# Two-layer network with gated linear attention, convolution, latent attention and experts

A Trainium2 kernel in raw Bass, and a series of changes to it. Each change is traced through the code, then its result is given.

The kernel runs L = 2 layers over a prompt and a sample of 128 tokens each: modulated normalisation, three mixers (gated linear attention, a convolution and latent attention) and 32 gated experts. Each engine has its own instruction stream with a loop over the layers, and order between engines comes from semaphores, most of them wrapped in `Signal`, whose `at(layer, k)` asks for `layer * per + k`. The sync engine streams weights through a ring of six slots. In the expert phase the scalar engine makes `hi`, the vector engine makes `lo`, Pool applies the gate, and the tensor engine alternates `up` and `down`, with the layer's output summed in banks 0 to 3. `hi` and `lo` hold one expert's weights per matrix, so each overwrite has to wait for the `used` count of the previous expert.

## The inputs

The reference program's inputs, by name, type and shape:

~~~text
x_prompt: float32 [1, 128, 1024]
x_sample: float32 [1, 128, 1024]
cache_ckv: float32 [1, 2, 128, 128]
cache_krope: float32 [1, 2, 128, 32]
state_gla_fwd: float32 [1, 2, 4, 64, 64]
state_gla_bwd: float32 [1, 2, 4, 64, 64]
c: float32 [1, 1024]
c_ctx: float32 [1024]
ada_w: float32 [2, 1024, 6144]
ada_b: float32 [2, 6144]
norm1_w: float32 [2, 1024]
norm2_w: float32 [2, 1024]
w_in: float32 [2, 1024, 1984]
gla_wg_f: float32 [2, 16, 256]
gla_bg_f: float32 [2, 256]
gla_wg_b: float32 [2, 16, 256]
gla_bg_b: float32 [2, 256]
gla_norm_w: float32 [2, 256]
conv_w: float32 [2, 31, 256]
conv_b: float32 [2, 256]
conv_ln_w: float32 [2, 256]
conv_ln_b: float32 [2, 256]
mla_qnorm_w: float32 [2, 256]
mla_wuq: float32 [2, 256, 768]
mla_kvnorm_w: float32 [2, 128]
mla_wukv: float32 [2, 128, 1024]
w_out: float32 [2, 1024, 1024]
moe_wg: float32 [2, 1024, 4]
moe_bg: float32 [2, 4]
moe_we: float32 [2, 1024, 32]
moe_be: float32 [2, 32]
moe_w1: float32 [2, 32, 1024, 256]
moe_w3: float32 [2, 32, 1024, 256]
moe_w2: float32 [2, 32, 256, 1024]
final_norm_w: float32 [1024]
~~~

## The kernel

This version passes the check below. Parts that the changes do not touch are left out, as marked.

~~~python
from contextlib import ExitStack
import concourse.bass as bass
import numpy as np
from concourse import mybir
F32 = mybir.dt.float32
F32R = mybir.dt.float32r
BF16 = mybir.dt.bfloat16
ALU = mybir.AluOpType
ACT = mybir.ActivationFunctionType
AX_X = mybir.AxisListType.X
P = 128
D = 1024
KT = D // P
L = 2
NS = 2
N = 128
T = NS * N
EPS = 1e-6
HEADS_G, DK = 4, 64
PAIRS = HEADS_G // 2
RANK = 16
TAU = 16.0
BLK = 32
NB = N // BLK
CLAMP = 80.0
CONV_K, CONV_W = 31, 256
PAD = CONV_K // 2
HEADS_M, NOPE, ROPE, VD = 8, 64, 32, 64
QK = NOPE + ROPE
Q_RANK, KV_RANK = 256, 128
KEYS = 3 * N
NG, EG = 4, 8
NE = NG * EG
FF = 256
GRID_W, THETA = 64, 10000.0
# ... lines 36 to 38 left out
W_Q, W_K, W_V, W_G, W_GF, W_A, W_B, W_CQ, W_CKV, W_KR = 0, 256, 512, 768, 1024, 1056, 1312, 1568, 1824, 1952
WIN = [[(W_CKV, 160), (W_GF, 32)], [(W_A, 256)], [(W_B, 256)], [(W_CQ, 256)],
       [(W_Q, 256)], [(W_K, 256)], [(W_V, 256)], [(W_G, 256)]]
U_CKV, U_A, U_B, U_CQ, U_Q, U_K, U_V, U_G = range(8)
ADA_UNITS, WIN_UNITS, WOUT_UNITS = 24, 8, 4
PRE = ADA_UNITS + WIN_UNITS + WOUT_UNITS
RING = 6
assert PRE % RING == 0
PER_SLOT = PRE // RING + NE // 2
ACT_STEPS, DVE_STEPS = 6, 73
# ... lines 49 to 70 left out
                c[NOPE + r, C_SIN:C_SIN + P] = np.sin(ang)
    for col, n in ((C_T8, EG), (C_T4, NG)):
        e = np.arange(n)
        c[:, col:col + n * n] = (e[None, :] < e[:, None]).astype(np.float32).reshape(1, n * n)
    return c
class Chain:
    def __init__(self, engine, signal):
        self.engine, self.signal, self.layer, self.n = engine, signal, 0, 0
    def start(self, layer):
        self.layer, self.n = layer, 0
    def link(self, instruction):
        self.n += 1
        instruction.then_inc(self.signal.sem, 1)
        self.engine.wait_ge(*self.signal.at(self.layer, self.n))
class Signal:
    def __init__(self, sem, per):
        self.sem, self.per = sem, per
    def at(self, layer, k):
        assert not isinstance(k, int) or 0 <= k <= self.per
        return self.sem, layer * self.per + k
def build(nc, a, o):
    ctx = ExitStack()
    with ctx:
        def sb(name, shape, dt=F32, scope=ctx):
            return scope.enter_context(nc.sbuf_tensor(name, shape, dt))
        def sem(name):
            return ctx.enter_context(nc.semaphore(name))
        def signal(name, per=1):
            return Signal(sem(name), per)
        gate_dram = nc.dram_tensor("gate_scratch", (L, NE, T), F32).ap()
# ... lines 101 to 126 left out
            def ms(name, shape):
                return sb(name, shape, F32, mx)
# ... lines 129 to 181 left out
        B = [ctx.enter_context(nc.psum_tensor(f"bank{i}", [P, 512], F32)) for i in range(8)]
# ... lines 183 to 194 left out
        gate_stored = signal("gate_stored", 16)
        out_stored = signal("out_stored", 6 * 16)
        y_stored = sem("y_stored")
        unit_done = signal("unit_done", PRE)
        hi_ready = [signal(f"hi_w{m}", NE) for m in "132"]
        lo_ready = [signal(f"lo_w{m}", NE) for m in "132"]
        used = [signal(f"used_w{m}", NE) for m in "132"]
        act_chain = signal("act_chain", ACT_STEPS)
        dve_chain = signal("dve_chain", DVE_STEPS)
        spare = sem("spare")
        init_done = sem("init_done")
        cond_ready = sem("cond_ready")
        condT_psum = sem("condT_psum")
# ... lines 208 to 287 left out
        cmean_psum = signal("cmean_psum")
        zc_ready = signal("zc_ready")
        zsq_ready = signal("zsq_ready")
        cvar_psum = signal("cvar_psum")
        zstd_ready = signal("zstd_ready")
        zn_ready = signal("zn_ready")
        conv_mixed = signal("conv_mixed", 2)
        lg_psum = signal("lg_psum")
        dif_ready = signal("dif_ready", 2)
        rexp_ready = signal("rexp_ready", 2)
        gate_ready = signal("gate_ready")
        gT_psum = signal("gT_psum")
        gT_ready = signal("gT_ready")
# ... lines 301 to 306 left out
        lhid_ready = signal("lhid_ready", NE)
        def held(eng):
            eng.sem_inc(spare, 1)
        block = ctx.enter_context(nc.Block())
        def ring_wait(eng, l, slot, k):
            eng.wait_ge(ring_landed[slot], (l * PER_SLOT + k) * 16)
        @block.sync
        def _(sp):
            sp.dma_start(cst[:, :], a["consts"]).then_inc(cst_landed, 16)
            for s, name in enumerate(("x_prompt", "x_sample")):
                sp.dma_start(hT[:, 4 * s:4 * s + 4, :].rearrange("p k t -> p (k t)"), a[name][0]).then_inc(x_landed, 16)
            sp.dma_start(cond[0:KT, :], a["c_ctx"].rearrange("(k p) -> k p", p=P)).then_inc(x_landed, 16)
            sp.dma_start(cond[KT:2 * KT, :], a["c"][0].rearrange("(k p) -> k p", p=P)).then_inc(x_landed, 16)
            def load(slot, k0, n, src):
                return sp.dma_start(ring[:, slot, :].rearrange("p (k n) -> p k n", n=256)[:, :, k0:k0 + n],
                                    src.rearrange("(k p) n -> p k n", p=P)).then_inc(ring_landed[slot], 16)
            with sp.Fori(0, L) as l:
                for m in range(3):
                    sp.wait_ge(*lo_ready[m].at(l, 0))
                for g in range(RING):
                    load(g, 0, 256, a["ada_w"][l, :, g * 256:(g + 1) * 256])
                with sp.Fori(1, ADA_UNITS // RING) as r:
                    for g in range(RING):
                        sp.wait_ge(unit_done.sem, l * PRE + r * RING + (g - RING + 1))
                        held(sp)
                        load(g, 0, 256, a["ada_w"][l, :, bass.ds(r * (RING * 256) + g * 256, 256)])
                for u, parts in enumerate(WIN):
                    g = ADA_UNITS + u
                    sp.wait_ge(*unit_done.at(l, g - RING + 1))
                    held(sp)
                    at = 0
                    for (c0, n), landed in zip(parts, (ring_landed[g % RING], gf_landed.sem)):
                        dst = ring[:, g % RING, :].rearrange("p (k n) -> p k n", n=256)[:, :, at:at + n]
                        sp.dma_start(dst, a["w_in"][l, :, c0:c0 + n].rearrange("(k p) n -> p k n", p=P)).then_inc(landed, 16)
                        at += n
                for u in range(WOUT_UNITS):
                    g = ADA_UNITS + WIN_UNITS + u
                    sp.wait_ge(*unit_done.at(l, g - RING + 1))
                    held(sp)
                    load(g % RING, 0, 256, a["w_out"][l, :, u * 256:(u + 1) * 256])
                def expert(m, e, par):
                    slot = 2 * m + par
                    if m == W2:
                        sp.dma_start(ring[:, slot, :].rearrange("p (m n) -> p m n", m=2),
                                     a["moe_w2"][l, e].rearrange("(m p) n -> p m n", p=P)).then_inc(ring_landed[slot], 16)
                    else:
                        load(slot, 0, 256, a["moe_w1" if m == W1 else "moe_w3"][l, e])
                for m, e in ((W1, 0), (W3, 0), (W1, 1), (W3, 1), (W2, 0)):
                    sp.wait_ge(*unit_done.at(l, PRE - RING + 2 * m + e + 1))
                    expert(m, e, e)
                for m, e in ((W1, 2), (W3, 2)):
                    sp.wait_ge(*lo_ready[m].at(l, e - 1))
                    expert(m, e, e % 2)
                sp.wait_ge(*unit_done.at(l, PRE))
                expert(W2, 1, 1)
                with sp.Fori(3, NE - 1, 2) as e:
                    for de in range(2):
                        for m, x in ((W1, de), (W3, de), (W2, de - 1)):
                            sp.wait_ge(lo_ready[m].sem, l * NE + e + (x - 1))
                            expert(m, e + x, (1 + x) % 2)
                for m, e in ((W1, 31), (W3, 31), (W2, 30), (W2, 31)):
                    sp.wait_ge(*lo_ready[m].at(l, e - 1))
                    expert(m, e, e % 2)
        @block.gpsimd
        def _(pool):
            pool.memset(glaw[:, :], 0.0).then_inc(init_done, 1)
            pool.memset(gfb[:, :], 1.0).then_inc(init_done, 1)
            pool.memset(zp[:, :, :, :], 0.0).then_inc(init_done, 1)
            pool.memset(epst[:, :], EPS).then_inc(init_done, 1)
            pool.memset(zero[:, :], 0.0).then_inc(init_done, 1)
            pool.wait_ge(init_done, 5)
            pool.wait_ge(cst_landed, 16)
            with pool.Fori(0, L) as l:
                pool.wait_ge(x_ready, l + 1)
                def rows(r0, n, src):
                    pool.dma_start(vecA[r0:r0 + n, :], src.rearrange("(r p) -> r p", p=P)).then_inc(vec_landed.sem, 16)
# ... lines 383 to 388 left out
                def par(dst, src):
                    pool.dma_start(dst, src).then_inc(par_landed.sem, 16)
# ... lines 391 to 403 left out
                par(wr[:, :, NG:NG + NE], a["moe_we"][l].rearrange("(k p) n -> p k n", p=P))
                par(rbias[:, 0:NG], a["moe_bg"][l].partition_broadcast(P))
                par(rbias[:, NG:NG + NE], a["moe_be"][l].partition_broadcast(P))
                pool.wait_ge(*kde_ready.at(l, 1))
                pool.tensor_tensor(kd[:, :, :, :], kd[:, :, :, :],
                                   kT[:, 0:1, :, :].broadcast_to([P, 2, PAIRS, N]), ALU.mult).then_inc(kd_ready.sem, 1)
                pool.wait_ge(*kd_ready.at(l, 1))
                pool.wait_ge(*qs_ready.at(l, 4))
                pool.tensor_tensor(rt[NOPE:QK, :, :], Qs[NOPE:QK, :, N:T],
                                   cst[NOPE:QK, C_COS:C_COS + N].unsqueeze(1).broadcast_to([ROPE, HEADS_M, N]),
                                   ALU.mult).then_inc(qcos_ready.sem, 1)
                pool.wait_ge(*qcos_ready.at(l, 1))
                pool.wait_ge(*kr_roped.at(l, 1))
                pool.wait_ge(*ctxT_copied.at(l, 2))
                held(pool)
                pool.tensor_copy(Ks[NOPE:QK, :, :], kr[NOPE:QK, :].unsqueeze(1).broadcast_to([ROPE, HEADS_M, KEYS])).then_inc(ks_rope.sem, 1)
                pool.wait_ge(*ks_rope.at(l, 1))
                pool.wait_ge(*gT_ready.at(l, 1))
                pool.dma_start(gate_dram[l], gT[:, :]).then_inc(gate_stored.sem, 16)
                pool.wait_ge(*gate_stored.at(l, 16))
                held(pool)
                def gate_load(e, par_):
                    pool.dma_start(gb[:, par_, :], gate_dram[l, e].partition_broadcast(P)).then_inc(gate_landed[par_].sem, 16)
                gate_load(0, 0)
                gate_load(1, 1)
                def gated_silu(e, e2, par_, last=False):
                    pool.wait_ge(gate_landed[par_].sem, l * (NE // 2 * 16) + e2 * 16 + 16)
                    pool.wait_ge(*silu_ready.at(l, e + 1))
                    pool.tensor_tensor(actg[:, par_, :].rearrange("p (m t) -> p m t", m=2),
                                       act1[:, par_, :].rearrange("p (m t) -> p m t", m=2),
                                       gb[:, par_:par_ + 1, :].broadcast_to([P, 2, T]), ALU.mult).then_inc(gated.sem, 1)
                    if not last:
                        pool.wait_ge(*gated.at(l, e + 1))
                        gate_load(e + 2, par_)
# ... lines 438 to 443 left out
        def _(act):
            chain = Chain(act, act_chain)
            def squares(l, which):
                for half in range(2):
                    k = slice(4 * half, 4 * half + 4)
                    act.activation(xn[:, k, :], xT[:, k, :], ACT.Square).then_inc(sq_ready.sem, 1)
            def root(l, which, bank):
                act.wait_ge(*ms_ready.at(l, which + 1))
                act.activation(std[:, :], bank[:, 0:T], ACT.Sqrt, scale=1.0 / D, bias=epst[:, 0:1]).then_inc(std_ready.sem, 1)
# ... lines 453 to 455 left out
            with act.Fori(0, L) as l:
# ... lines 457 to 493 left out
                act.wait_ge(*b_copied.at(l, 2))
                act.activation(qx[:, :, :, :], bS[:, :, PAIRS:2 * PAIRS, :], ACT.Exp).then_inc(qxe_ready.sem, 1)
                for d, last in ((0, N - 1), (1, 0)):
                    for r in range(PAIRS):
# ... lines 498 to 501 left out
                act.wait_ge(*dq_ready.at(l, 1))
                act.activation(qd[:, :, :, :], qd[:, :, :, :], ACT.Exp).then_inc(dqe_ready.sem, 1)
                for d in range(2):
                    act.wait_ge(*dk_ready.at(l, d + 1))
                    act.activation(kdec[:, d], kdec[:, d], ACT.Exp).then_inc(dke_ready.sem, 1)
                for b, bank in enumerate((3, 4, 6, 7)):
                    act.wait_ge(*q_psum.at(l, b + 1))
# ... lines 509 to 526 left out
                    act.wait_ge(*pv_psum.at(l, b + 1))
                    act.activation(mixT[:, 4 + 2 * b:6 + 2 * b, :].rearrange("p k t -> p (k t)"), B[2 * b][:, :], ACT.Copy).then_inc(mla_ready.sem, 1)
                act.wait_ge(*o_psum.at(l, 1))
                act.activation(u1[:, 0, :], B[4][:, :], ACT.Square).then_inc(osq_ready.sem, 1)
                act.wait_ge(*kdT_psum.at(l, 1))
                act.activation(kdS[:, :, :].rearrange("p c t -> p (c t)"), B[6][:, :], ACT.Copy).then_inc(kdS_ready.sem, 1)
                act.wait_ge(*out_stored.at(l, 0))
                act.wait_ge(*st_psum.at(l, 1))
                act.activation(s_out[:, :, :, :].rearrange("p d r v -> p (d r v)"), B[7][:, :], ACT.Copy).then_inc(st_ready.sem, 1)
                act.wait_ge(*cko_psum.at(l, 1))
                chain.link(act.activation(ckv_out[:, :], B[6][:, 0:KV_RANK], ACT.Copy))
                act.activation(kr_out[:, :], B[6][:, KV_RANK:KV_RANK + ROPE], ACT.Copy).then_inc(cko_ready.sem, 1)
                act.wait_ge(*zc_ready.at(l, 1))
                act.activation(sq_c[:, 0:2, :], zc[:, :, :], ACT.Square).then_inc(zsq_ready.sem, 1)
                act.wait_ge(*oms_psum.at(l, 1))
                act.activation(u1[:, 1, :], B[5][:, :], ACT.Sqrt, scale=1.0 / DK, bias=epst[:, 0:1]).then_inc(ostd_ready.sem, 1)
                act.wait_ge(*cvar_psum.at(l, 1))
                act.activation(std[:, :], B[1][:, T:2 * T], ACT.Sqrt, scale=1.0 / CONV_W, bias=epst[:, 0:1]).then_inc(zstd_ready.sem, 1)
                act.wait_ge(*st_ready.at(l, 1))
                for d, name in enumerate(("new_fwd", "new_bwd")):
                    for hh in range(2):
                        act.dma_start(o[name][0, l].rearrange("(r two) k v -> two k r v", two=2)[hh],
                                      s_out[DK * hh:DK * hh + DK, d, :, DK * hh:DK * hh + DK]).then_inc(out_stored.sem, 16)
                act.wait_ge(*cko_ready.at(l, 1))
                act.dma_start(o["new_ckv"][0, l], ckv_out[:, :]).then_inc(out_stored.sem, 16)
                act.dma_start(o["new_krope"][0, l], kr_out[:, :]).then_inc(out_stored.sem, 16)
                act.wait_ge(*zn_ready.at(l, 1))
                for m in range(2):
                    act.activation(mixT[:, 2 + m, :], zc[:, m, :], ACT.Silu, scale=parT[:, R_CW + m:R_CW + m + 1],
                                   bias=parT[:, R_CLB + m:R_CLB + m + 1]).then_inc(conv_mixed.sem, 1)
                act.wait_ge(*x_mid.at(l, 1))
                squares(l, 1)
                root(l, 1, B[4])
                def split_hi(m, e, par_, k):
                    ring_wait(act, l, 2 * m + par_, PRE // RING + k)
                    act.wait_ge(*used[m].at(l, e))
                    act.activation(hi[:, m, :], ring[:, 2 * m + par_, :], ACT.Copy).then_inc(hi_ready[m].sem, 1)
                split_hi(W1, 0, 0, 1)
                act.wait_ge(*h_ready.at(l, 2))
                act.activation(h_hi[:, :, :], hT[:, :, :], ACT.Copy).then_inc(hhi_ready.sem, 1)
                split_hi(W3, 0, 0, 1)
                for i, (src, n) in enumerate(((rv[:, 0], NG), (rv[:, 5], EG))):
                    act.wait_ge(*dif_ready.at(l, i + 1))
                    act.activation(src[:, :, 0:n], src[:, :, 0:n], ACT.Exp).then_inc(rexp_ready.sem, 1)
                def step(e, e2, par_):
                    nxt = 1 - par_
                    split_hi(W1, e + 1, nxt, e2 + 1 + par_)
                    act.wait_ge(*used[W1].at(l, e + 1))
                    act.activation(act1[:, par_, :], B[4 + par_][:, :], ACT.Silu).then_inc(silu_ready.sem, 1)
                    split_hi(W3, e + 1, nxt, e2 + 1 + par_)
                    act.wait_ge(*hid_ready.at(l, e + 1))
                    act.activation(hid_hi[:, par_, :], hid[:, par_, :], ACT.Copy).then_inc(hhid_ready.sem, 1)
                    split_hi(W2, e, par_, e2 + 1)
# ... lines 580 to 583 left out
                e = NE - 1
                act.wait_ge(*used[W1].at(l, e + 1))
                act.activation(act1[:, 1, :], B[5][:, :], ACT.Silu).then_inc(silu_ready.sem, 1)
                act.wait_ge(*hid_ready.at(l, e + 1))
                act.activation(hid_hi[:, 1, :], hid[:, 1, :], ACT.Copy).then_inc(hhid_ready.sem, 1)
                split_hi(W2, e, 1, NE // 2)
            assert chain.n == ACT_STEPS, chain.n
            act.wait_ge(x_ready, L + 1)
            squares(L, 0)
            root(L, 0, B[4])
            for b in range(4):
                act.wait_ge(yt_psum, b + 1)
                act.activation(xn[:, 2 * b:2 * b + 2, :].rearrange("p k t -> p (k t)"), B[b][:, :], ACT.Copy).then_inc(y_copied, 1)
            for s, name in enumerate(("y_prompt", "y_sample")):
                act.wait_ge(y_copied, 2 * s + 2)
                act.dma_start(o[name][0], xn[:, 4 * s:4 * s + 4, :].rearrange("p k t -> p (k t)")).then_inc(y_stored, 16)
            act.wait_ge(y_stored, 32)
            act.wait_ge(*out_stored.at(L, 0))
        @block.tensor
        def _(pe):
            def feature_sums(l, which, bank):
                for k in range(KT):
                    if k % 4 == 0:
                        pe.wait_ge(*sq_ready.at(l, 2 * which + k // 4 + 1))
                    ins = pe.matmul(bank[:, 0:T], ones, xn[:, k, :], start=(k == 0), stop=(k == KT - 1))
                ins.then_inc(ms_ready.sem, 1)
# ... lines 610 to 619 left out
            with pe.Fori(0, L) as l:
# ... lines 621 to 635 left out
                def unit(g):
                    ring_wait(pe, l, g % RING, g // RING + 1)
                    return ring[:, g % RING, :].rearrange("p (k n) -> p k n", n=256)
                def project(out, w, c0, n, x):
                    for k in range(KT):
                        ins = pe.matmul(out, w[:, k, c0:c0 + n], x[:, k, :], start=(k == 0), stop=(k == KT - 1))
                    return ins
                def feature_unit(g, bank, x):
                    w = unit(g)
                    project(bank[:, 0:T], w, 0, P, x)
                    project(bank[:, T:2 * T], w, P, P, x).then_inc(unit_done.sem, 1)
# ... lines 647 to 675 left out
                rot = cst[NOPE:QK, C_ROT:C_ROT + ROPE]
                pe.matmul(B[5][NOPE:QK, 2 * N:3 * N], rot, kr[NOPE:QK, 2 * N:3 * N], start=True, stop=True).then_inc(rot_psum.sem, 1)
                pe.wait_ge(*csq_ready.at(l, 1))
                pe.wait_ge(*ckv_copied.at(l, 1))
# ... lines 680 to 699 left out
                                            cqn[:, m, :], start=(m == 0), stop=(m == 1))
                    ins.then_inc(q_psum.sem, 1)
                pe.wait_ge(*kr_roped.at(l, 1))
                pe.wait_ge(*ctxT_copied.at(l, 2))
                for b, bank in enumerate((1, 5)):
                    pe.wait_ge(*qs_ready.at(l, 2 * b + 2))
                    held(pe)
                    pe.matmul(B[bank][NOPE:QK, :], rot, Qs[NOPE:QK, 4 * b:4 * b + 4, N:T], start=True, stop=True).then_inc(rot_psum.sem, 1)
                for h in range(HEADS_M):
                    if h < 4:
                        pe.wait_ge(*qs_ready.at(l, h + 1))
                    else:
                        pe.wait_ge(*ks_ready.at(l, h - 3))
                    pe.matmul(B[(3, 4, 6, 7)[h % 4]][0:NOPE, 0:KEYS], wukv[:, h, 0:NOPE], ckvn[:, :], start=True, stop=True).then_inc(k_psum.sem, 1)
                pe.wait_ge(*q_roped.at(l, 1))
                pe.wait_ge(*ks_ready.at(l, 5))
                for kb, bank in enumerate((1, 5, 3)):
                    pe.matmul(B[bank][:, :].rearrange("p (h n) -> p h n", n=VD), ckvn[:, kb * N:kb * N + N], wukv[:, :, NOPE:NOPE + VD],
                              start=True, stop=True).then_inc(v_psum.sem, 1)
                def gla_scores(d):
                    if d == 0:
                        pe.wait_ge(*b_copied.at(l, 2))
                    for hh in range(2):
                        if d == 1:
                            pe.wait_ge(*att_ready.at(l, hh + 1))
                        for c in range(NS * PAIRS):
                            for blk in range(NB):
                                c0 = c * N + blk * BLK
                                ins = pe.matmul(B[2 * hh][:, c0:c0 + BLK], kdec[DK * hh:DK * hh + DK, d, c, blk, :],
                                                qd[DK * hh:DK * hh + DK, d, c, blk * BLK:(blk + 1) * BLK],
                                                start=True, stop=True)
                        ins.then_inc(att_psum.sem, 1)
                pe.wait_ge(*qd_ready.at(l, 1))
                pe.wait_ge(*kt_ready.at(l, 1))
                gla_scores(0)
                pe.wait_ge(*ks_ready.at(l, 8))
                pe.wait_ge(*ks_rope.at(l, 1))
                for b, bank in enumerate((4, 6)):
                    for h in range(4 * b, 4 * b + 4):
# ... lines 739 to 749 left out
                for j, bank in enumerate((4, 6, 7, 1, 5, 3)):
                    for i in range(4):
                        ins = pe.transpose(B[bank][:, i * N:i * N + N], pr[:, 4 * j + i, :], ident)
                    ins.then_inc(prT_psum.sem, 1)
                pe.wait_ge(*att_ready.at(l, 4))
                pe.wait_ge(*prT_ready.at(l, 6))
                for r in range(HEADS_M // 2):
# ... lines 757 to 767 left out
                for r in range(PAIRS):
                    for s in range(NS):
                        for hh in range(2):
                            rows = slice(DK * hh, DK * hh + DK)
                            out = B[4][rows, r * T + s * N:r * T + s * N + N]
                            h = 2 * r + hh
                            for d in range(2):
                                ins = pe.matmul(out, vS[:, s, h * DK:(h + 1) * DK], att[:, d, hh * 4 + s * PAIRS + r, :],
                                                start=(d == 0), stop=(s == 0 and d == 1))
                            if s == 1:
                                for d in range(2):
                                    ins = pe.matmul(out, s0[rows, d, r, :], qx[rows, d, r, :], start=False, stop=(d == 1))
                ins.then_inc(o_psum.sem, 1)
                pe.wait_ge(*kd_ready.at(l, 1))
                for d in range(2):
                    for r in range(PAIRS):
# ... lines 784 to 798 left out
                pe.wait_ge(*osq_ready.at(l, 1))
                pe.matmul(B[5][:, :], blk64, u1[:, 0, :], start=True, stop=True).then_inc(oms_psum.sem, 1)
                pe.wait_ge(*zsq_ready.at(l, 1))
                for m in range(2):
# ... lines 803 to 805 left out
                pe.wait_ge(*gla_ready.at(l, 1))
                pe.wait_ge(*conv_mixed.at(l, 2))
                for u in range(WOUT_UNITS):
                    feature_unit(ADA_UNITS + WIN_UNITS + u, B[u], mixT)
                feature_sums(l, 1, B[4])
                pe.wait_ge(*h_ready.at(l, 2))
                for s in range(NS):
                    for k in range(KT):
                        ins = pe.matmul(B[5][:, s * (NG + NE):(s + 1) * (NG + NE)], hT[:, k, s * N:s * N + N], wr[:, k, :],
                                        start=(k == 0), stop=(k == KT - 1))
                ins.then_inc(lg_psum.sem, 1)
                for b in range(4):
                    pe.matmul(B[b][:, :], zero[:, 0:P], zero[:, :], start=True, stop=False, skip_group_check=True)
                def passes(out, m, tiles, x_hi, x_lo, start, stop):
                    n = len(tiles)
                    for i, (c0, x) in enumerate(tiles):
                        for j, (w, v) in enumerate(((hi, x_hi), (hi, x_lo), (lo, x_hi))):
                            ins = pe.matmul(out, w[:, m, c0:c0 + P], x(v), start=(start and i == 0 and j == 0),
                                            stop=(stop and i == n - 1 and j == 2), skip_group_check=not start)
                    return ins
                def up(m, e, bank):
                    pe.wait_ge(*lo_ready[m].at(l, e + 1))
                    for f in range(2):
                        ins = passes(bank[:, f * T:f * T + T], m,
                                     [(k * 256 + f * P, lambda v, k=k: v[:, k, :]) for k in range(KT)],
                                     h_hi, h_lo, True, True)
                    ins.then_inc(used[m].sem, 1)
                def down(e, par_):
                    pe.wait_ge(*lo_ready[W2].at(l, e + 1))
                    pe.wait_ge(*lhid_ready.at(l, e + 1))
                    for k in range(KT):
                        ins = passes(B[k // 2][:, (k % 2) * T:(k % 2) * T + T], W2,
                                     [(m * D + k * P, lambda v, m=m: v[:, par_, m * T:m * T + T]) for m in range(2)],
                                     hid_hi, hid_lo, False, False)
                    ins.then_inc(used[W2].sem, 1)
                pe.wait_ge(*hlo_ready.at(l, 1))
                up(W1, 0, B[4])
                pe.wait_ge(*cko_ready.at(l, 1))
                up(W3, 0, B[6])
                pe.wait_ge(*gate_ready.at(l, 1))
                for s in range(NS):
                    ins = pe.transpose(B[7][0:NE, s * N:s * N + N], gate[:, s, :, :].rearrange("p g e -> p (g e)"), ident)
                ins.then_inc(gT_psum.sem, 1)
                pe.wait_ge(*gT_ready.at(l, 1))
                held(pe)
                def step(e, par_, first=False):
                    nxt = 1 - par_
                    if not first:
                        pe.wait_ge(*silu_ready.at(l, e))
                    up(W1, e + 1, B[4 + nxt])
                    if not first:
                        pe.wait_ge(*hid_ready.at(l, e))
                    up(W3, e + 1, B[6 + nxt])
                    down(e, par_)
                with pe.Fori(0, NE // 2 - 1) as e2:
                    for par_ in range(2):
                        step(e2 * 2 + par_, par_)
                step(NE - 2, 0)
# ... lines 864 to 874 left out
        def _(dve):
            chain = Chain(dve, dve_chain)
            link = chain.link
            def normalise(l, which):
                dve.wait_ge(*std_ready.at(l, which + 1))
                link(dve.reciprocal(rstd[:, :], std[:, :]))
                link(dve.tensor_tensor(xn[:, :, :], xT[:, :, :], rstd[:, :].unsqueeze(1).broadcast_to([P, KT, T]), ALU.mult))
            def modulate(which):
                for k in range(KT):
                    for s in range(NS):
                        ins = dve.tensor_scalar(hT[:, k, s * N:s * N + N], xn[:, k, s * N:s * N + N],
                                                amp[:, which, k, s:s + 1], modT[:, 24 * which + k, s:s + 1], ALU.mult, ALU.add)
                ins.then_inc(h_ready.sem, 1)
            def gated_residual(l, which):
                for k in range(KT):
                    if which == 0 and k % 2 == 0:
                        dve.wait_ge(*unit_done.at(l, ADA_UNITS + WIN_UNITS + k // 2 + 1))
                    for s in range(NS):
                        ins = dve.scalar_tensor_tensor(xT[:, k, s * N:s * N + N], B[k // 2][:, (k % 2) * T + s * N:(k % 2) * T + s * N + N],
                                                       modT[:, 24 * which + 16 + k, s:s + 1], xT[:, k, s * N:s * N + N], ALU.mult, ALU.add)
                return ins
# ... lines 896 to 904 left out
            with dve.Fori(0, L) as l:
# ... lines 906 to 935 left out
                def taps(k0, k1):
                    for k in range(k0, k1):
                        for m in range(2):
                            w = convT[:, 2 * k + m:2 * k + m + 1]
                            src = zp[:, m, :, k:k + N]
                            if k == 0:
                                ins = dve.tensor_scalar(acc[:, m, :, :], src, w, None, ALU.mult)
                            else:
                                ins = dve.scalar_tensor_tensor(acc[:, m, :, :], src, w, acc[:, m, :, :], ALU.mult, ALU.add)
                        link(ins)
# ... lines 946 to 962 left out
                C = NS * PAIRS
# ... lines 964 to 968 left out
                link(ins)
                dve.tensor_scalar(qd[:, :, :, :], qd[:, :, :, :], CLAMP, None, ALU.min).then_inc(dq_ready.sem, 1)
                for d in range(2):
                    ref = BLK // 2 - 1 + d
                    cum = bS[:, d].rearrange("p c (i t) -> p c i t", t=BLK)
                    link(dve.tensor_tensor(kdec[:, d], cum[:, :, :, ref:ref + 1].broadcast_to([P, C, NB, N]),
                                           bS[:, d].unsqueeze(2).broadcast_to([P, C, NB, N]), ALU.subtract))
                    dve.tensor_scalar(kdec[:, d], kdec[:, d], CLAMP, None, ALU.min).then_inc(dk_ready.sem, 1)
                dve.wait_ge(*q_copied.at(l, 1))
                dve.wait_ge(*qxe_ready.at(l, 1))
                dve.tensor_tensor(qx[:, :, :, :], qx[:, :, :, :], qT[:, 1:2, :, :].broadcast_to([P, 2, PAIRS, N]), ALU.mult).then_inc(qx_ready.sem, 1)
                dve.wait_ge(*dqe_ready.at(l, 1))
                qflat = qT[:, :, :, :].rearrange("p s r t -> p (s r t)")
# ... lines 982 to 985 left out
                for d in range(2):
                    dve.wait_ge(*dke_ready.at(l, d + 1))
                    dve.tensor_tensor(kdec[:, d], kdec[:, d], kflat.unsqueeze(2).broadcast_to([P, C, NB, N]), ALU.mult).then_inc(kt_ready.sem, 1)
                for b, bank in enumerate((1, 5)):
                    dve.wait_ge(*rot_psum.at(l, 2 + b))
                    ins = dve.tensor_tensor(rt2[NOPE:QK, 4 * b:4 * b + 4, :], B[bank][NOPE:QK, :].rearrange("p (h t) -> p h t", t=N),
                                            sin.unsqueeze(1).broadcast_to([ROPE, 4, N]), ALU.mult)
                link(ins)
                dve.wait_ge(*qcos_ready.at(l, 1))
                dve.tensor_tensor(Qs[NOPE:QK, :, N:T], rt[NOPE:QK, :, :], rt2[NOPE:QK, :, :], ALU.add).then_inc(q_roped.sem, 1)
                for h in range(HEADS_M):
                    dve.wait_ge(*k_psum.at(l, h + 1))
                    dve.tensor_copy(Ks[0:NOPE, h, :], B[(3, 4, 6, 7)[h % 4]][0:NOPE, 0:KEYS]).then_inc(ks_ready.sem, 1)
                def masked(d):
                    for hh in range(2):
                        dve.wait_ge(*att_psum.at(l, 2 * d + hh + 1))
                        dve.tensor_tensor(att[:, d, 4 * hh:4 * hh + 4, :], B[2 * hh][:, :].rearrange("p (h t) -> p h t", t=N),
                                          mask[d].unsqueeze(1).broadcast_to([P, 4, N]), ALU.mult).then_inc(att_ready.sem, 1)
                masked(0)
                for b, bank in enumerate((4, 6)):
                    dve.wait_ge(*sc_psum.at(l, b + 1))
                    dve.tensor_reduce(mx_s[:, 4 * b:4 * b + 4], B[bank][:, :].rearrange("p (h t) -> p h t", t=N), AX_X, ALU.max)
                for b, bank in enumerate((7, 1, 5, 3)):
# ... lines 1009 to 1043 left out
                def split_lo(m, e, par_):
                    dve.wait_ge(*hi_ready[m].at(l, e + 1))
                    dve.tensor_tensor(lo[:, m, :], ring[:, 2 * m + par_, :], hi[:, m, :].bitcast(F32), ALU.subtract).then_inc(lo_ready[m].sem, 1)
# ... lines 1047 to 1053 left out
                def ranks(buf, tie, v, n, out):
                    other = v.unsqueeze(2).broadcast_to([P, NS, n, n])
                    own_ = v.unsqueeze(3).broadcast_to([P, NS, n, n])
                    dve.tensor_tensor(buf[:, 0], other, own_, ALU.is_gt)
                    link(dve.tensor_tensor(buf[:, 1], other, own_, ALU.is_equal))
                    link(dve.tensor_tensor(buf[:, 2].rearrange("p s i j -> p s (i j)"), buf[:, 1].rearrange("p s i j -> p s (i j)"),
                                           tie.unsqueeze(1).broadcast_to([P, NS, n * n]), ALU.mult))
                    link(dve.tensor_tensor(buf[:, 3], buf[:, 0], buf[:, 2], ALU.add))
                    link(dve.tensor_reduce(out, buf[:, 3], AX_X, ALU.add))
# ... lines 1063 to 1089 left out
                def hidden(e, par_):
                    dve.wait_ge(*used[W3].at(l, e + 1))
                    dve.wait_ge(*gated.at(l, e + 1))
                    dve.tensor_tensor(hid[:, par_, :], actg[:, par_, :], B[6 + par_][:, :], ALU.mult).then_inc(hid_ready.sem, 1)
                    dve.wait_ge(*hhid_ready.at(l, e + 1))
                    dve.tensor_tensor(hid_lo[:, par_, :], hid[:, par_, :], hid_hi[:, par_, :].bitcast(F32), ALU.subtract).then_inc(lhid_ready.sem, 1)
                def step(e, par_):
                    nxt = 1 - par_
                    split_lo(W1, e + 1, nxt)
                    dve.wait_ge(*used[W3].at(l, e + 1))
                    split_lo(W3, e + 1, nxt)
                    hidden(e, par_)
                    split_lo(W2, e, par_)
                with dve.Fori(0, NE // 2 - 1) as e2:
                    for par_ in range(2):
                        step(e2 * 2 + par_, par_)
                step(NE - 2, 0)
                hidden(NE - 1, 1)
                split_lo(W2, NE - 1, 1)
                dve.wait_ge(*used[W2].at(l, NE))
                gated_residual(l, 1).then_inc(x_ready, 1)
            assert chain.n == DVE_STEPS, chain.n
            chain.start(L)
            dve.wait_ge(x_ready, L + 1)
            normalise(L, 0)
            for k in range(KT):
                ins = dve.tensor_scalar(hT[:, k, :], xn[:, k, :], parT[:, R_FIN + k:R_FIN + k + 1], None, ALU.mult)
            ins.then_inc(y_scaled, 1)
_INS = ["x_prompt", "x_sample", "cache_ckv", "cache_krope", "state_gla_fwd", "state_gla_bwd", "c", "c_ctx",
# ... lines 1119 to 1121 left out
_OUTS = [("y_prompt", (1, N, D)), ("y_sample", (1, N, D)), ("new_ckv", (1, L, N, KV_RANK)), ("new_krope", (1, L, N, ROPE)),
         ("new_fwd", (1, L, HEADS_G, DK, DK)), ("new_bwd", (1, L, HEADS_G, DK, DK))]
def kernel(**inputs):
# ... lines 1125 to 1128 left out
    for name in _INS + ["consts"]:
        v = constants() if name == "consts" else np.ascontiguousarray(inputs[name])
        arrays[f"in_{name}"] = v
        a[name] = nc.dram_tensor(f"in_{name}", v.shape, F32, kind="ExternalInput").ap()
    for name, shape in _OUTS:
        o[name] = nc.dram_tensor(f"out_{name}", shape, F32, kind="ExternalOutput").ap()
# ... lines 1135 to 1138 left out
~~~

## The check

Each version is built for the chip and then run in the instruction-level simulator with its race detector on. The run must end, and the outputs must be finite and agree with the reference within bounds. A version can fail by a data race (a PSUM bank conflict among them), a semaphore race, a deadlock, NaN or inf, wrong values, a read of memory that it has not written, or a refusal by the build. The simulator fills memory that was never written with NaN and refuses most reads of bytes that still belong to an earlier tile.

## Change 1, to the kernel above

~~~diff
--- before.py
+++ after.py
@@ -412,16 +412,12 @@
                 pool.tensor_tensor(rt[NOPE:QK, :, :], Qs[NOPE:QK, :, N:T],
                                    cst[NOPE:QK, C_COS:C_COS + N].unsqueeze(1).broadcast_to([ROPE, HEADS_M, N]),
                                    ALU.mult).then_inc(qcos_ready.sem, 1)
-                pool.wait_ge(*qcos_ready.at(l, 1))
                 pool.wait_ge(*kr_roped.at(l, 1))
                 pool.wait_ge(*ctxT_copied.at(l, 2))
-                held(pool)
                 pool.tensor_copy(Ks[NOPE:QK, :, :], kr[NOPE:QK, :].unsqueeze(1).broadcast_to([ROPE, HEADS_M, KEYS])).then_inc(ks_rope.sem, 1)
-                pool.wait_ge(*ks_rope.at(l, 1))
                 pool.wait_ge(*gT_ready.at(l, 1))
                 pool.dma_start(gate_dram[l], gT[:, :]).then_inc(gate_stored.sem, 16)
                 pool.wait_ge(*gate_stored.at(l, 16))
-                held(pool)
                 def gate_load(e, par_):
                     pool.dma_start(gb[:, par_, :], gate_dram[l, e].partition_broadcast(P)).then_inc(gate_landed[par_].sem, 16)
                 gate_load(0, 0)
~~~

The change removes Pool's waits on its own `qcos_ready` and `ks_rope`, and the two `held` calls before the `Ks` copy and the first `gate_load`. Two things are to be checked: whether the copy into `Ks` shares no bytes with the `rt` multiplication that may still be running, and whether `gate_load` reads `gate_dram` only after `gate_stored` has reached its full count for the layer.

The multiplication reads `Qs` and `cst` and writes `rt`; the copy reads `kr` and writes `Ks`. In the kernel above the copy and the vector engine's `q_roped` addition, which reads `rt` and writes `Qs`, may both run once `qcos_ready` is up, so `Ks` already lies apart from `rt` and `Qs`, and `kr` from `Qs`; `kr` is a tensor of its own, and `rt` is part of `xn`. Both Pool instructions start at partition 64 and cover 32, so each Q7 core has the same partitions in both and takes its shares in turn. `pool.wait_ge(*kd_ready.at(l, 1))` still separates them from the 128-partition multiplication before. The next one, in `gated_silu`, waits on `silu_ready`, which needs PE's `up`, issued after PE's waits on `q_roped` and `ks_rope`.

One store a layer adds 16 to `gate_stored`, whose period is 16. `pool.wait_ge(*gate_stored.at(l, 16))` asks for 16 and then 32, the full count, and still stands in front of `gate_load(0, 0)`. The removed `held` only added 1 to `spare`, so every `gate_load` is issued after the store has landed.

Verdict: it passes the check.

Result: the version passed the check.

## Change 2, to the kernel above

This one passes the check and is taken as given; a later change starts from it.

~~~diff
--- before.py
+++ after.py
@@ -997,9 +997,9 @@
                     dve.wait_ge(*k_psum.at(l, h + 1))
                     dve.tensor_copy(Ks[0:NOPE, h, :], B[(3, 4, 6, 7)[h % 4]][0:NOPE, 0:KEYS]).then_inc(ks_ready.sem, 1)
                 def masked(d):
-                    for hh in range(2):
-                        dve.wait_ge(*att_psum.at(l, 2 * d + hh + 1))
-                        dve.tensor_tensor(att[:, d, 4 * hh:4 * hh + 4, :], B[2 * hh][:, :].rearrange("p (h t) -> p h t", t=N),
+                    for s in range(NS):
+                        dve.wait_ge(*att_psum.at(l, 2 * d + s + 1))
+                        dve.tensor_tensor(att[:, d, 4 * s:4 * s + 4, :], B[2 * s][:, :].rearrange("p (h t) -> p h t", t=N),
                                           mask[d].unsqueeze(1).broadcast_to([P, 4, N]), ALU.mult).then_inc(att_ready.sem, 1)
                 masked(0)
                 for b, bank in enumerate((4, 6)):
~~~

## Change 3, to the kernel above

~~~diff
--- before.py
+++ after.py
@@ -598,7 +598,6 @@
                 act.wait_ge(y_copied, 2 * s + 2)
                 act.dma_start(o[name][0], xn[:, 4 * s:4 * s + 4, :].rearrange("p k t -> p (k t)")).then_inc(y_stored, 16)
             act.wait_ge(y_stored, 32)
-            act.wait_ge(*out_stored.at(L, 0))
         @block.tensor
         def _(pe):
             def feature_sums(l, which, bank):
~~~

The change removes the scalar engine's last wait, on `out_stored.at(L, 0)`, and leaves the wait on `y_stored` as the end of its stream. Two things are to be checked: whether the last layer's six stores that increment `out_stored` are known to have landed before the kernel ends, and whether the wait on `out_stored.at(l, 0)` inside the loop guards every rewrite of `s_out`, `ckv_out` and `kr_out`.

Each layer issues four stores of `s_out` and one each of `ckv_out` and `kr_out` on the scalar engine's queue, which makes 6 * 16 = 96 increments. The two stores of `xn` follow on that same queue. Each goes from 128 partitions to 128 DRAM rows and so runs on all 16 DMA engines, and `act.wait_ge(y_stored, 32)` asks for every increment of both. The Trainium skill, "DMA: Bandwidth & Descriptors", states that an engine consumes a ring in order and that an increment lands only after every earlier write from that engine. At 32, all 16 engines have therefore also landed their parts of the six stores in front.

Inside the loop `act.wait_ge(*out_stored.at(l, 0))` comes before the writes of `s_out`, `ckv_out` and `kr_out` in the scalar engine's program. It asks for 0 in layer 0 and for 96 in layer 1, which is all six stores of layer 0. With L = 2 there is no later rewrite. The removed line was the last of its stream, so no later instruction loses an order.

Verdict: it passes the check.

Result: the version passed the check.

## Change 4, on top of change 2

~~~diff
--- before.py
+++ after.py
@@ -86,7 +86,6 @@
     def __init__(self, sem, per):
         self.sem, self.per = sem, per
     def at(self, layer, k):
-        assert not isinstance(k, int) or 0 <= k <= self.per
         return self.sem, layer * self.per + k
 def build(nc, a, o):
     ctx = ExitStack()
@@ -291,7 +290,7 @@
         cvar_psum = signal("cvar_psum")
         zstd_ready = signal("zstd_ready")
         zn_ready = signal("zn_ready")
-        conv_mixed = signal("conv_mixed", 2)
+        conv_mixed = signal("conv_mixed")
         lg_psum = signal("lg_psum")
         dif_ready = signal("dif_ready", 2)
         rexp_ready = signal("rexp_ready", 2)
@@ -333,7 +332,6 @@
                 for u, parts in enumerate(WIN):
                     g = ADA_UNITS + u
                     sp.wait_ge(*unit_done.at(l, g - RING + 1))
-                    held(sp)
                     at = 0
                     for (c0, n), landed in zip(parts, (ring_landed[g % RING], gf_landed.sem)):
                         dst = ring[:, g % RING, :].rearrange("p (k n) -> p k n", n=256)[:, :, at:at + n]
@@ -342,7 +340,6 @@
                 for u in range(WOUT_UNITS):
                     g = ADA_UNITS + WIN_UNITS + u
                     sp.wait_ge(*unit_done.at(l, g - RING + 1))
-                    held(sp)
                     load(g % RING, 0, 256, a["w_out"][l, :, u * 256:(u + 1) * 256])
                 def expert(m, e, par):
                     slot = 2 * m + par
@@ -703,7 +700,6 @@
                 pe.wait_ge(*ctxT_copied.at(l, 2))
                 for b, bank in enumerate((1, 5)):
                     pe.wait_ge(*qs_ready.at(l, 2 * b + 2))
-                    held(pe)
                     pe.matmul(B[bank][NOPE:QK, :], rot, Qs[NOPE:QK, 4 * b:4 * b + 4, N:T], start=True, stop=True).then_inc(rot_psum.sem, 1)
                 for h in range(HEADS_M):
                     if h < 4:
@@ -717,17 +713,19 @@
                     pe.matmul(B[bank][:, :].rearrange("p (h n) -> p h n", n=VD), ckvn[:, kb * N:kb * N + N], wukv[:, :, NOPE:NOPE + VD],
                               start=True, stop=True).then_inc(v_psum.sem, 1)
                 def gla_scores(d):
-                    if d == 0:
-                        pe.wait_ge(*b_copied.at(l, 2))
-                    for hh in range(2):
-                        if d == 1:
-                            pe.wait_ge(*att_ready.at(l, hh + 1))
-                        for c in range(NS * PAIRS):
-                            for blk in range(NB):
-                                c0 = c * N + blk * BLK
-                                ins = pe.matmul(B[2 * hh][:, c0:c0 + BLK], kdec[DK * hh:DK * hh + DK, d, c, blk, :],
-                                                qd[DK * hh:DK * hh + DK, d, c, blk * BLK:(blk + 1) * BLK],
-                                                start=True, stop=True)
+                    for s in range(NS):
+                        if d == 0:
+                            pe.wait_ge(*b_copied.at(l, s + 1))
+                        else:
+                            pe.wait_ge(*att_ready.at(l, s + 1))
+                        for r in range(PAIRS):
+                            for hh in range(2):
+                                for blk in range(NB):
+                                    c0 = (r * 2 + hh) * N + blk * BLK
+                                    ins = pe.matmul(B[2 * s][:, c0:c0 + BLK],
+                                                    kdec[DK * hh:DK * hh + DK, d, s * PAIRS + r, blk, :],
+                                                    qd[DK * hh:DK * hh + DK, d, s * PAIRS + r, blk * BLK:(blk + 1) * BLK],
+                                                    start=True, stop=True)
                         ins.then_inc(att_psum.sem, 1)
                 pe.wait_ge(*qd_ready.at(l, 1))
                 pe.wait_ge(*kt_ready.at(l, 1))
@@ -772,7 +770,7 @@
                             out = B[4][rows, r * T + s * N:r * T + s * N + N]
                             h = 2 * r + hh
                             for d in range(2):
-                                ins = pe.matmul(out, vS[:, s, h * DK:(h + 1) * DK], att[:, d, hh * 4 + s * PAIRS + r, :],
+                                ins = pe.matmul(out, vS[:, s, h * DK:(h + 1) * DK], att[:, d, s * 4 + h, :],
                                                 start=(d == 0), stop=(s == 0 and d == 1))
                             if s == 1:
                                 for d in range(2):
~~~

The change groups `gla_scores` and its reader by sample, drops several `held` calls and the assertion in `Signal.at`, and gives `conv_mixed` a period of 1. Two things are to be checked: whether `gla_scores`, `masked` and the reader of `att` agree on each head's place in `B[2 * s]`, and whether the wait on `conv_mixed.at(l, 2)` covers both convolution writes of `mixT` in every layer.

`gla_scores` puts sample s, pair r, half hh at column `(r * 2 + hh) * N` of `B[2 * s]`. `masked` carries that bank to `att[:, d, 4 * s:4 * s + 4, :]`, and the reader takes `s * 4 + h` with `h = 2 * r + hh`, so the places agree. For s = 0, r = 0, however, four matmuls with hh = 0 contract over partitions 0 to 63, and the next four, with hh = 1, over 64 to 127. All write 32 columns on all 128 partitions of `B[0]`, with no wait between. The version it starts from gave each half its own bank, `B[2 * hh]`. The Trainium skill, "PSUM — Partial Sum Buffer", states that unordered writes from different row tiles of one tiling mode into one bank and quadrant collide, with an error at 4 or more columns. The fifth matmul thus collides with the fourth.

`conv_mixed.at(l, 2)` asks for 2 in layer 0 and 3 in layer 1, where two increments take the count from 2 to 4. Layer 1's second convolution write of `mixT` is uncovered, and the assertion against it is gone. That second fault needs layer 1; the collision is met in layer 0.

Verdict: it fails with a data race.

Result: the version failed with a data race.

~~~text
PsumBankConflict: PSUM bank conflict (core 0): PE WRITE(bank0) and the earlier PE WRITE(bank0) both use PSUM bank 0, partitions 0-31, and nothing orders them: the earlier instruction is PE instruction #596 and engine PE is only synchronized with PE instructions through #586. PSUM collision: two Tensor Engine matmuls from different row tiles (stationary operands at SBUF partitions 0 and 64, tiling mode 64x128) write the same PSUM bank quadrant (partitions 0-127 and 0-127) without ordering. The PE array runs different row tiles of one tiling mode concurrently; on trn2 this is NRT error 1004 (PSUM_COLLISION) at 4 or more fp32 columns per matmul and silently wrong sums at 1-2 columns. Order the two with a semaphore wait, or put them on different banks. (neuron-cc's scheduler fences such pairs, in a pass concourse does not run; Tile serializes the accesses to each PSUM bank.)
[cut]
~~~

## Change 5, to the kernel above

~~~diff
--- before.py
+++ after.py
@@ -407,12 +407,10 @@
                 pool.wait_ge(*kde_ready.at(l, 1))
                 pool.tensor_tensor(kd[:, :, :, :], kd[:, :, :, :],
                                    kT[:, 0:1, :, :].broadcast_to([P, 2, PAIRS, N]), ALU.mult).then_inc(kd_ready.sem, 1)
-                pool.wait_ge(*kd_ready.at(l, 1))
                 pool.wait_ge(*qs_ready.at(l, 4))
                 pool.tensor_tensor(rt[NOPE:QK, :, :], Qs[NOPE:QK, :, N:T],
                                    cst[NOPE:QK, C_COS:C_COS + N].unsqueeze(1).broadcast_to([ROPE, HEADS_M, N]),
                                    ALU.mult).then_inc(qcos_ready.sem, 1)
-                pool.wait_ge(*qcos_ready.at(l, 1))
                 pool.wait_ge(*kr_roped.at(l, 1))
                 pool.wait_ge(*ctxT_copied.at(l, 2))
                 held(pool)
~~~

The change removes two waits in which Pool waits for its own multiplications, on `kd_ready` and on `qcos_ready`, and keeps both increments. Two things are to be checked: whether the multiplications into `kd` and `rt` and the copy into `Ks` touch no bytes of one another, and whether the readers of `kd` and `rt` on other engines wait on `kd_ready` and `qcos_ready` themselves.

The first multiplication reads `kd` and `kT` and writes `kd`, the second reads `Qs` and `cst` and writes `rt`, and the copy reads `kr` and writes `Ks`. PE reads `kd` only after its wait on `q_roped`, for which `rt` is read, so `kd` and `rt` are live together in separate bytes. The readers wait for themselves: PE has `pe.wait_ge(*kd_ready.at(l, 1))` and the vector engine `dve.wait_ge(*qcos_ready.at(l, 1))`. The printed lines show no shared bytes, and the readers are covered.

Pool's own cores decide. The Trainium skill, "GPSIMD Engine Reference", states that consecutive Pool instructions are no barrier between the eight Q7 cores. Each core takes 16 partitions, counted from the instruction's start. The `kd` multiplication covers 128 from 0, so core 4 has 64 to 79. The `rt` multiplication starts at NOPE = 64, so core 0 has 64 to 79. Only `qs_ready` now stands between them; PE's wait on `kd_ready` comes after `q_roped`, which itself needs `rt`. Core 0 may read those partitions while core 4 still does, and two cores reading the same 16 at once can corrupt data and hang the engine.

Verdict: it fails with a data race.

Result: the version failed with a data race.

~~~text
RaceCondition: Serialization hazard (Pool instruction with Q7 core 4 reading SBUF partitions 64-79 then Pool instruction with Q7 core 0 reading SBUF partitions 64-79): the earlier instruction is Pool instruction #38 and engine Pool is only synchronized with Pool instructions through #9 when the current instruction issues; two Q7 cores both reading, or both writing, the same 16 SBUF partitions at the same time can corrupt data and hang the Pool engine (seen on trn2 hardware). Make the Pool engine wait for the earlier instruction's completion before it issues the current one.
Earlier instruction:
I-497 :  PL TensorTensor wait:S[kde_ready]>=R[Pool_tmp_414] out=[dt.float32@kd_set:[[512, 128], [1, 512]]] in=[dt.float32@kd_set:[[512, 128], [1, 512]], dt.float32@kT_set:[[512, 128], [0, 2], [1, 256]]] op=AluOpType.mult  update:S[kd_ready]++1
[cut]
~~~

## Change 6, to the kernel above

~~~diff
--- before.py
+++ after.py
@@ -74,14 +74,14 @@
         c[:, col:col + n * n] = (e[None, :] < e[:, None]).astype(np.float32).reshape(1, n * n)
     return c
 class Chain:
-    def __init__(self, engine, signal):
-        self.engine, self.signal, self.layer, self.n = engine, signal, 0, 0
+    def __init__(self, engine, steps):
+        self.engine, self.steps, self.layer, self.n = engine, steps, 0, 0
     def start(self, layer):
         self.layer, self.n = layer, 0
     def link(self, instruction):
         self.n += 1
-        instruction.then_inc(self.signal.sem, 1)
-        self.engine.wait_ge(*self.signal.at(self.layer, self.n))
+        instruction.then_inc(self.steps.sem, 1)
+        self.engine.wait_ge(*self.steps.at(self.layer, self.n))
 class Signal:
     def __init__(self, sem, per):
         self.sem, self.per = sem, per
@@ -198,7 +198,7 @@
         unit_done = signal("unit_done", PRE)
         hi_ready = [signal(f"hi_w{m}", NE) for m in "132"]
         lo_ready = [signal(f"lo_w{m}", NE) for m in "132"]
-        used = [signal(f"used_w{m}", NE) for m in "132"]
+        used = [signal("used_w1", NE), signal("used_w3", NE), signal("used_w2", NE + 1)]
         act_chain = signal("act_chain", ACT_STEPS)
         dve_chain = signal("dve_chain", DVE_STEPS)
         spare = sem("spare")
@@ -321,8 +321,6 @@
                 return sp.dma_start(ring[:, slot, :].rearrange("p (k n) -> p k n", n=256)[:, :, k0:k0 + n],
                                     src.rearrange("(k p) n -> p k n", p=P)).then_inc(ring_landed[slot], 16)
             with sp.Fori(0, L) as l:
-                for m in range(3):
-                    sp.wait_ge(*lo_ready[m].at(l, 0))
                 for g in range(RING):
                     load(g, 0, 256, a["ada_w"][l, :, g * 256:(g + 1) * 256])
                 with sp.Fori(1, ADA_UNITS // RING) as r:
@@ -367,6 +365,9 @@
                 for m, e in ((W1, 31), (W3, 31), (W2, 30), (W2, 31)):
                     sp.wait_ge(*lo_ready[m].at(l, e - 1))
                     expert(m, e, e % 2)
+                for m in range(3):
+                    sp.wait_ge(*lo_ready[m].at(l, NE))
+                held(sp)
         @block.gpsimd
         def _(pool):
             pool.memset(glaw[:, :], 0.0).then_inc(init_done, 1)
@@ -530,7 +531,6 @@
                 act.activation(u1[:, 0, :], B[4][:, :], ACT.Square).then_inc(osq_ready.sem, 1)
                 act.wait_ge(*kdT_psum.at(l, 1))
                 act.activation(kdS[:, :, :].rearrange("p c t -> p (c t)"), B[6][:, :], ACT.Copy).then_inc(kdS_ready.sem, 1)
-                act.wait_ge(*out_stored.at(l, 0))
                 act.wait_ge(*st_psum.at(l, 1))
                 act.activation(s_out[:, :, :, :].rearrange("p d r v -> p (d r v)"), B[7][:, :], ACT.Copy).then_inc(st_ready.sem, 1)
                 act.wait_ge(*cko_psum.at(l, 1))
@@ -559,7 +559,10 @@
                 root(l, 1, B[4])
                 def split_hi(m, e, par_, k):
                     ring_wait(act, l, 2 * m + par_, PRE // RING + k)
-                    act.wait_ge(*used[m].at(l, e))
+                    if m == W2:
+                        act.wait_ge(*used[m].at(l, e + 1))
+                    elif not isinstance(e, int) or e > 0:
+                        act.wait_ge(*used[m].at(l, e))
                     act.activation(hi[:, m, :], ring[:, 2 * m + par_, :], ACT.Copy).then_inc(hi_ready[m].sem, 1)
                 split_hi(W1, 0, 0, 1)
                 act.wait_ge(*h_ready.at(l, 2))
@@ -587,6 +590,7 @@
                 act.wait_ge(*hid_ready.at(l, e + 1))
                 act.activation(hid_hi[:, 1, :], hid[:, 1, :], ACT.Copy).then_inc(hhid_ready.sem, 1)
                 split_hi(W2, e, 1, NE // 2)
+                act.wait_ge(*out_stored.at(l, 6 * 16))
             assert chain.n == ACT_STEPS, chain.n
             act.wait_ge(x_ready, L + 1)
             squares(L, 0)
@@ -815,7 +819,8 @@
                                         start=(k == 0), stop=(k == KT - 1))
                 ins.then_inc(lg_psum.sem, 1)
                 for b in range(4):
-                    pe.matmul(B[b][:, :], zero[:, 0:P], zero[:, :], start=True, stop=False, skip_group_check=True)
+                    ins = pe.matmul(B[b][:, :], zero[:, 0:P], zero[:, :], start=True, stop=False, skip_group_check=True)
+                ins.then_inc(used[W2].sem, 1)
                 def passes(out, m, tiles, x_hi, x_lo, start, stop):
                     n = len(tiles)
                     for i, (c0, x) in enumerate(tiles):
@@ -848,13 +853,11 @@
                 ins.then_inc(gT_psum.sem, 1)
                 pe.wait_ge(*gT_ready.at(l, 1))
                 held(pe)
-                def step(e, par_, first=False):
+                def step(e, par_):
                     nxt = 1 - par_
-                    if not first:
-                        pe.wait_ge(*silu_ready.at(l, e))
+                    pe.wait_ge(*silu_ready.at(l, e + 1))
                     up(W1, e + 1, B[4 + nxt])
-                    if not first:
-                        pe.wait_ge(*hid_ready.at(l, e))
+                    pe.wait_ge(*hid_ready.at(l, e + 1))
                     up(W3, e + 1, B[6 + nxt])
                     down(e, par_)
                 with pe.Fori(0, NE // 2 - 1) as e2:
@@ -1106,7 +1109,7 @@
                 step(NE - 2, 0)
                 hidden(NE - 1, 1)
                 split_lo(W2, NE - 1, 1)
-                dve.wait_ge(*used[W2].at(l, NE))
+                dve.wait_ge(*used[W2].at(l, NE + 1))
                 gated_residual(l, 1).then_inc(x_ready, 1)
             assert chain.n == DVE_STEPS, chain.n
             chain.start(L)
~~~

The change counts the zeroing matmuls in `used[W2]`, moves the `lo_ready` and `out_stored` waits to the layer's end, advances the tensor engine's `step` waits by one expert, and renames a `Chain` field. Two things are to be checked: whether every wait on `used[W2]` allows for the extra increment, and whether the waits on `silu_ready.at(l, e + 1)` and `hid_ready.at(l, e + 1)` close no cycle between engines.

`used[W2]` gets 33 increments a layer, one from the zeroing and one from each of 32 `down` calls, and its period is `NE + 1`. `split_hi(W2, e, ...)` waits for `at(l, e + 1)`: the zeroing and `down` of experts 0 to e - 1. The vector engine's `at(l, NE + 1)` is all 33. W1 and W3 lose their wait at e = 0, but the scalar engine closed the previous layer with `used[W1]` and `hid_ready` at 32, and `hidden` had waited for `used[W3]` at 32.

In PE's `step`, `silu_ready` at e + 1 needs `up` of W1 for expert e. `hid_ready` at e + 1 needs that result, `up` of W3 for expert e, and splits of expert e + 1 that wait for those same two calls; ring loads wait for splits of earlier experts. The last W2 split in front of them, of expert e - 1, waits for the zeroing and `down` of experts 0 to e - 2. PE issues all of these calls before step e, so no circle closes.

The moved waits, `lo_ready[m].at(l, NE)` and `out_stored.at(l, 6 * 16)`, equal `at(l + 1, 0)` and precede the next layer's ring loads and its write of `s_out`.

Verdict: it passes the check.

Result: the version passed the check.
